# A change to a kernel

A Trainium2 kernel in Tile. Each change is traced through the code before it is run; then its result is given, and at the end why.

## The inputs

From the reference program:

~~~python
D_MODEL = 1024
BATCH = 1
SEQ = 1024
DEPTH = 1
HEAD_DIM = 64
ATTN_WIDTH = D_MODEL // 2
N_ATTN_HEADS = ATTN_WIDTH // HEAD_DIM
REC_WIDTH = D_MODEL - ATTN_WIDTH
REC_BLOCKS = 8
REC_BLOCK = REC_WIDTH // REC_BLOCKS
MIX_WIDTH = ATTN_WIDTH + REC_WIDTH
IN_WIDTH = 3 * ATTN_WIDTH + 2 * REC_WIDTH
REC_CONV = 4
LRU_C = 8.0
D_FF = 3 * D_MODEL
FFN_CONV = 3
WINDOW_DILATIONS = ((128, 1), (512, 4), (2048, 16))
BLOCK = 128
ROPE_THETA = 10000.0
EPS = 1e-6
NEG_INF = -1e30
kernel_name = "hybrid_dilated_attn_rglru_convffn"
_first_inputs = setup_inputs
_narrow_inputs = setup_inputs
~~~

The reference program's inputs, by name, type and shape:

~~~text
x: float32 [1, 1024, 1024]
positions: int32 [1, 1024]
g_mix: float32 [1, 1024]
w_in: float32 [1, 1024, 2560]
q_norm_g: float32 [1, 64]
k_norm_g: float32 [1, 64]
rec_conv_w: float32 [1, 4, 512]
rec_conv_b: float32 [1, 512]
w_rg: float32 [1, 8, 64, 64]
b_rg: float32 [1, 8, 64]
w_ig: float32 [1, 8, 64, 64]
b_ig: float32 [1, 8, 64]
lru_lambda: float32 [1, 512]
g_attn_out: float32 [1, 512]
g_rec_out: float32 [1, 512]
w_out: float32 [1, 1024, 1024]
g_ffn: float32 [1, 1024]
w_up: float32 [1, 1024, 6144]
ffn_conv_w: float32 [1, 3, 6144]
ffn_conv_b: float32 [1, 6144]
w_down: float32 [1, 3072, 1024]
~~~

## The kernel

This version passes the check below. Parts that the changes do not touch are left out, as marked.

~~~python
from contextlib import ExitStack
import concourse.bass as bass
import concourse.tile as tile
from concourse import mybir
from concourse._compat import with_exitstack
F32 = mybir.dt.float32
F32R = mybir.dt.float32r
I32 = mybir.dt.int32
AF = mybir.ActivationFunctionType
OP = mybir.AluOpType
AX = mybir.AxisListType
PSUM = bass.MemoryType.PSUM
P = 128
S = 1024
D = 1024
NK = D // P
NT = S // P
H = 8
HD = 64
W = 512
DFF = 3072
NF = DFF // P
EPS = 1e-6
MAGIC = 12582912.0
INV2PI = 0.15915494309189535
PI2_1 = 6.28125
PI2_2 = 0.0019350051879882812
PI2_3 = 3.019916050561733e-07
PI = 3.1415925
E1 = 2.718281828459045
V_GMIX, V_GFFN, V_GATT, V_GREC = 0, 8, 16, 20
V_RCW, V_RCB, V_BRG, V_BIG, V_LAM = 24, 40, 44, 48, 52
V_FCW, V_FCB = 56, 200
NVEC = 248
NW2 = 9
NRAW = 3
C_MASK, C_MID, C_ID, C_ONE, C_SEL, C_BLK, C_FREQ = 0, 512, 640, 768, 896, 1024, 1028
NCST = 1072
@with_exitstack
def layer_kernel(ctx, tc, xN, xP, pos, vec, qkg, cst, w_in, w_rg, w_ig, w_out, w_up, w_down, out):
    nc = tc.nc
    V, A, G, T = nc.vector, nc.scalar, nc.gpsimd, nc.tensor
    def pool(name, side="left", space=bass.MemoryType.SB):
        st = ctx.enter_context(ExitStack())
        p = st.enter_context(tc.tile_pool(name=name, bufs=1, space=space, side=side, reuse_waits="tile"))
        return p, st
    cp, _ = pool("cp")
    sp, _ = pool("sp")
    sp.tile([P, 8], F32, name="even")
    pw, _ = pool("pw")
    py, py_close = pool("py")
    dr = ctx.enter_context(tc.tile_pool(name="dr", bufs=1, space=bass.MemoryType.DRAM))
    edge, _ = pool("edge", "right")
    edge.tile([P, 120], F32, name="edge")
    pr, pr_close = pool("pr", "right")
    pa, pa_close = pool("pa", "right")
    pk, pk_close = pool("pk")
    ps, ps_close = pool("psA", space=PSUM)
    cur = [ps]
    nmm = [3]
    def big(p, tag, bufs, dt=F32):
        return p.tile([P, S], dt, name=tag, tag=tag, bufs=bufs)
    nw2 = [0]
    attn = [False]
    def w2():
        nw2[0] += 1
        second = nw2[0] % NW2 >= NW2 - 2 and not attn[0]
        t = pw.tile([P, 2, W], F32R, name="w2", tag="w2b" if second else "w2", bufs=2 if second else NW2 - 2)
        return t[:, 0, :], t[:, 1, :]
    def stg():
        return py.tile([P, 2, W], F32R, name="stg", tag="stg", bufs=2)
    def mm(name="mm"):
        return cur[0].tile([P, S], F32, name=name, tag="mm", bufs=nmm[0])
    def sm(name="sm"):
        return cur[0].tile([P, W], F32, name=name, tag="sm", bufs=2)
    def cols(n, name, bufs=2):
        return sp.tile([P, n], F32, name=name, tag=name, bufs=bufs)
    def load_piece(src):
        raw = pw.tile([P, W], F32, name="raw", tag="raw", bufs=NRAW)
        nc.sync.dma_start(out=raw, in_=src)
        return raw
    def split_piece(raw, get=None, eng=None):
        hi, lo = get or w2()
        A.activation(hi, raw, AF.Copy)
        (eng or V).tensor_tensor(lo, raw, hi.bitcast(F32), op=OP.subtract)
        return hi, lo
    def mm3(dst, wh, wl, xh, xl, first, last):
        T.matmul(dst, wh, xh, start=first, stop=False)
        T.matmul(dst, wh, xl, start=False, stop=False)
        T.matmul(dst, wl, xh, start=False, stop=last)
    CH = [slice(0, 512), slice(512, 1024)]
    def blocked(x):
        return x.rearrange("p (q r i) -> p q r i", r=4, i=32)
    def natural(x):
        return x.rearrange("p (q i r) -> p q r i", r=4, i=32)
    consts = cp.tile([P, NCST], F32, name="consts")
    onesr = cp.tile([P, P], F32R, name="onesr")
    vecs = cp.tile([P, NVEC], F32, name="vecs")
    qkgs = cp.tile([P, 2 * HD], F32, name="qkgs")
    posi = cp.tile([P, NT], I32, name="posi")
# ... lines 101 to 107 left out
    def vc(base, i):
        return vecs[:, base + i:base + i + 1]
    mh = cp.tile([P, 1], F32, name="mh")
    V.memset(mh, -0.5)
    warm = cp.tile([P, 1], F32, name="warm")
    A.activation(warm, mh, AF.Tanh)
    nc.sync.dma_start(out=vecs, in_=vec)
    def win_src(k, g):
        return w_in[k * P:(k + 1) * P, g * W:(g + 1) * W]
    xraw, wraw = [], []
    def load_x(k):
        x = big(pa, "xr", 4) if k < 4 else big(pr, "cv", 5)
        src = xP[k * P:(k + 1) * P, :]
        if k == 0:
            nc.sync.dma_start(out=x[:, CH[0]], in_=src[:, CH[0]])
            wraw.append(load_piece(win_src(k, 3)))
            nc.sync.dma_start(out=x[:, CH[1]], in_=src[:, CH[1]])
        else:
            nc.sync.dma_start(out=x, in_=src)
            if k in (3, 5):
                w = big(pr, "lt", 3).rearrange("p (a w) -> p a w", a=2)
                nc.sync.dma_start(out=w, in_=w_in[k * P:(k + 2) * P, 3 * W:4 * W].rearrange("(a p) w -> p a w", p=P))
                wraw.extend([w[:, 0, :], w[:, 1, :]])
            elif k not in (4, 6):
                wraw.append(load_piece(win_src(k, 3)))
        xraw.append(x)
    wz = big(pa, "ga", 4)
    V.memset(wz[:, 0:W], 0.0)
    wp = sm("warm")
    for _ in range(3):
        T.matmul(wp[:, 0:384], wz[:, 0:P], wz[:, 0:384], start=True, stop=True)
    for k in range(4):
        load_x(k)
    nc.sync.dma_start(out=consts, in_=cst)
    G.tensor_copy(onesr, ones)
    nc.sync.dma_start(out=qkgs, in_=qkg)
    nc.sync.dma_start(out=posi, in_=pos)
    def rstd_cols(src, n, scale, name, bufs=2):
        ms = cols(n, name + "_m", bufs)
        V.tensor_scalar(ms, src, scale, EPS, op0=OP.mult, op1=OP.add)
        r = cols(n, name, bufs)
        G.tensor_tensor(r, ms, mh.to_broadcast([P, n]), op=OP.pow)
        return r
    def stat_cols(s2, p=None):
        p = sm("stat") if p is None else p
        for t in range(NT):
            T.matmul(p[:, t:t + 1], s2[:, t * P:(t + 1) * P], ones[:, 0:1], start=True, stop=True)
        return p
    def dg_tile(dt=F32):
        return py.tile([P, W], dt, name="dg", tag="dg", bufs=2)
    def rows_of(r, dst, get=None, split=False):
        parts, dt, lhs = [r], F32, ones
        if split:
            rh = sp.tile([P, NT], F32R, name="rh", tag="rh", bufs=1)
            rl = cols(NT, "rlo", 1)
            V.tensor_copy(rh, r)
            V.tensor_tensor(rl, r, rh.bitcast(F32), op=OP.subtract)
            parts, dt, lhs = [rh.bitcast(F32), rl], F32R, onesr
        for c in range(2):
            p = (get or sm)("rows")
            for i, part in enumerate(parts):
# ... lines 169 to 171 left out
                T.matmul(p, lhs, dg, start=i == 0, stop=i == len(parts) - 1)
            A.activation(dst[:, CH[c]], p, AF.Copy)
    s2 = big(pa, "ga", 4)
    xh, xl = [], []
    for k in range(NK):
        xh.append(big(pk, "xa", 16, F32R))
        xl.append(big(pk, "xa", 16, F32R))
    wxr, wgr = [], []
    xr01 = [mm("xr0"), mm("xr1")]
    for k in range(NK):
        x = xraw[k]
        cs = CH if k == 0 else [slice(0, S)]
        for i, c in enumerate(cs):
            A.activation(xh[k][:, c], x[:, c], AF.Copy, scale=vc(V_GMIX, k))
            if i == 0:
                wxr.append(split_piece(wraw[k]))
            V.scalar_tensor_tensor(xl[k][:, c], x[:, c], vc(V_GMIX, k), xh[k][:, c].bitcast(F32),
                                   op0=OP.mult, op1=OP.subtract)
        if k + 4 < NK:
            load_x(k + 4)
# ... lines 192 to 195 left out
    for k in range(NK):
        if k == 0:
            A.activation(s2, xraw[k], AF.Square)
        else:
            sq = big(pa, "ga", 4)
            A.activation(sq, xraw[k], AF.Square)
            G.tensor_tensor(s2, s2, sq, op=OP.add)
    def proj_f(w, f, name):
        p = mm(name)
        for k in range(NK):
            for c in range(2):
                mm3(p[:, CH[c]], w[k][0][:, f * P:(f + 1) * P], w[k][1][:, f * P:(f + 1) * P],
                    xh[k][:, CH[c]], xl[k][:, CH[c]], k == 0, k == NK - 1)
        return p
    def rope_tables():
        n = NT * 32
        wk = big(pa, "ga", 4)
        ang, kf, r, c = (wk[:, i * n:(i + 1) * n] for i in range(4))
        posf = cols(NT, "posf", 1)
        V.tensor_copy(posf, posi)
        a3 = ang.rearrange("p (t j) -> p t j", j=32)
        V.tensor_tensor(a3, posf.unsqueeze(2).to_broadcast([P, NT, 32]),
                        freq.unsqueeze(1).to_broadcast([P, NT, 32]), op=OP.mult)
        V.tensor_scalar(kf, ang, INV2PI, MAGIC, op0=OP.mult, op1=OP.add)
        V.tensor_scalar(kf, kf, MAGIC, None, op0=OP.subtract)
        V.scalar_tensor_tensor(r, kf, -PI2_1, ang, op0=OP.mult, op1=OP.add)
        V.scalar_tensor_tensor(r, kf, -PI2_2, r, op0=OP.mult, op1=OP.add)
# ... lines 223 to 229 left out
        cos3 = kf.rearrange("p (t j) -> p t j", j=32)
        gs = cols(4 * HD, "gs", 1)
        V.tensor_scalar(gs[:, 0:64], qkgs[:, 0:64], -0.125, None, op0=OP.mult)
        V.tensor_copy(gs[:, 64:128], qkgs[:, 64:128])
        V.tensor_scalar(gs[:, 128:256], gs[:, 0:128], -1.0, None, op0=OP.mult)
        tabs = []
        for i in range(2):
# ... lines 237 to 239 left out
            def gb(o):
                return gs[:, o:o + 32].unsqueeze(1).to_broadcast([P, NT, 32])
            V.tensor_tensor(ta[:, :, 0:32], cos3, gb(i * 64), op=OP.mult)
            V.tensor_tensor(ta[:, :, 32:64], cos3, gb(i * 64 + 32), op=OP.mult)
            V.tensor_tensor(tb[:, :, 0:32], sin3, gb(128 + i * 64 + 32), op=OP.mult)
            V.tensor_tensor(tb[:, :, 32:64], sin3, gb(i * 64), op=OP.mult)
            tabs.append((ta, tb))
        return tabs
    gws = []
    for i, wsrc in enumerate((w_rg, w_ig)):
        gw = pw.tile([P, 4, P], F32, name="raw", tag="raw", bufs=NRAW)
# ... lines 251 to 254 left out
        gh, gl_ = (x.rearrange("p (f c) -> p f c", c=P) for x in (lambda t: (t[:, 0, :], t[:, 1, :]))(stg()))
        A.activation(gh, gw, AF.Copy)
        V.tensor_tensor(gl_, gw, gh.bitcast(F32), op=OP.subtract)
        gws.append((gh, gl_))
    pstat = stat_cols(s2)
    rcol = rstd_cols(pstat[:, 0:NT], NT, 1.0 / D, "rcol", 1)
    xr_ps = [xr01[0], xr01[1], proj_f(wxr, 2, "xr2")]
    rB = big(pa, "ga", 4)
# ... lines 263 to 268 left out
    base = cp.tile([P, 1], F32, name="base")
# ... lines 270 to 272 left out
    V.tensor_scalar(z, e1, 2.0, None, op0=OP.add)
    V.reciprocal(z, z)
    V.tensor_tensor(z, z, e1, op=OP.mult)
    V.tensor_tensor(z2, z, z, op=OP.mult)
    V.tensor_scalar(spt, z2, 1.0 / 17, 1.0 / 15, op0=OP.mult, op1=OP.add)
    for q in (13, 11, 9, 7, 5, 3, 1):
        V.tensor_tensor(spt, spt, z2, op=OP.mult)
        V.tensor_scalar(spt, spt, 1.0 / q, None, op0=OP.add)
    V.tensor_tensor(spt, spt, z, op=OP.mult)
    V.tensor_scalar(z, lam, -1.0, 0.0, op0=OP.mult, op1=OP.max)
    V.scalar_tensor_tensor(spt, spt, 2.0, z, op0=OP.mult, op1=OP.add)
    V.tensor_scalar(spt, spt, 2.0, None, op0=OP.mult)
# ... lines 285 to 292 left out
    def rec_evac(f, p):
        xs[f] = big(pa, "xr", 4)
        if f == 0:
            y = big(pr, "cv", 5)
            A.activation(y, p, AF.Copy)
            p = y
        V.tensor_tensor(natural(xs[f]), blocked(p), blocked(rB), op=OP.mult)
    def rec_conv(f):
        x, y = xs[f], big(pr, "cv", 5)
        A.activation(y, x, AF.Identity, bias=vc(V_RCB, f), scale=vc(V_RCW, 3 * 4 + f))
        for j in (1, 2, 3):
            V.scalar_tensor_tensor(y[:, j:], x[:, 0:S - j], vc(V_RCW, (3 - j) * 4 + f), y[:, j:],
                                   op0=OP.mult, op1=OP.add)
        hi, lo = big(pr, "cv", 5, F32R), big(pr, "cv", 5, F32R)
        A.activation(hi, y, AF.Copy)
        V.tensor_tensor(lo, y, hi.bitcast(F32), op=OP.subtract)
        xc[f] = (y, hi, lo)
    def rec_gates(f):
        y, hi, lo = xc[f]
        th = []
        for i in range(2):
            p = mm("gate")
            for c in range(2):
                mm3(p[:, CH[c]], gws[i][0][:, f, :], gws[i][1][:, f, :], hi[:, CH[c]], lo[:, CH[c]], True, True)
            t = big(pr, "lt", 3)
            A.activation(t, p, AF.Tanh, bias=hb[:, i * 4 + f:i * 4 + f + 1], scale=0.5)
            th.append(t)
        t, ti = th
        e = big(pr, "lt", 3)
        A.activation(e, t, AF.Exp, bias=ns4[:, f:f + 1], scale=ns4[:, f:f + 1])
        A.activation(t, t, AF.Tanh, bias=spt[:, f:f + 1], scale=spt[:, f:f + 1])
        A.activation(e, e, AF.Copy, bias=0.5, scale=0.5)
        V.scalar_tensor_tensor(ti, ti, 1.0, y, op0=OP.add, op1=OP.mult)
        V.tensor_tensor(e, e, t, op=OP.mult)
        A.activation(t, e, AF.Copy, bias=1.0, scale=-2.0)
        V.scalar_tensor_tensor(e, e, 1.0, e, op0=OP.subtract, op1=OP.mult)
        late[f] = (t, ti, e)
    def rec_scan(f):
        t, ti, e = late[f]
        A.activation(e, e, AF.Sqrt, scale=-1.0)
        V.tensor_tensor(ti, ti, e, op=OP.mult)
        V.tensor_tensor_scan(e, t, ti, 0.0, op0=OP.mult, op1=OP.add)
        A.activation(gl[f], gl[f], AF.Gelu_apprx_tanh)
        G.tensor_tensor(gl[f], gl[f], e, op=OP.mult)
    def gr_evac(f, p):
        g = big(py, "gl", 4)
        V.tensor_tensor(natural(g), blocked(p), blocked(rB), op=OP.mult)
        gl[f] = g
    def rec_norm():
# ... lines 342 to 347 left out
        pst = stat_cols(s2r)
        rr = rstd_cols(pst[:, 0:NT], NT, 1.0 / 512, "rrec", 1)
        rrB = big(pr, "cv", 5)
        rows_of(rr, rrB)
        for f in range(4):
            V.scalar_tensor_tensor(gl[f], gl[f], vc(V_GREC, f), rrB, op0=OP.mult, op1=OP.mult)
    def pieces(g):
        return [split_piece(load_piece(win_src(k, g)), eng=G if g == 1 and k % 2 else None) for k in range(NK)]
    def proj_t(w, tp, name):
        p = mm(name)
        for k in range(NK):
            for j in range(2):
                ts = slice((2 * tp + j) * P, (2 * tp + j + 1) * P)
                o = p[:, CH[j]]
                T.matmul(o, xh[k][:, ts], w[k][0], start=k == 0, stop=False)
                T.matmul(o, xl[k][:, ts], w[k][0], start=False, stop=False)
                T.matmul(o, xh[k][:, ts], w[k][1], start=False, stop=k == NK - 1)
        return p
    def qk_norm_rope(p, tp, tab, last=False):
        y, sq = big(pa, "xr", 4), big(pa, "ga", 4)
        for j in range(2):
            A.activation(y[:, CH[j]], p[:, CH[j]], AF.Copy, scale=rcol[:, 2 * tp + j:2 * tp + j + 1])
        A.activation(sq, y, AF.Square)
        y3 = y.rearrange("p (h d) -> p h d", d=HD)
        ss = cols(16, "ss")
        V.tensor_reduce(out=ss, in_=sq.rearrange("p (h d) -> p h d", d=HD), axis=AX.X, op=OP.add)
        r = rstd_cols(ss, 16, 1.0 / HD, "qkr")
        V.tensor_tensor(y3, y3, r.unsqueeze(2).to_broadcast([P, 16, HD]), op=OP.mult)
        ta, tb = tab
        for j in range(2):
# ... lines 378 to 383 left out
            V.tensor_tensor(yj, yj, ta[:, t:t + 1, :].to_broadcast([P, H, HD]), op=OP.mult)
        (V if last else G).tensor_tensor(y, y, sq, op=OP.add)
        return y
    stores = {n: [dr.tile([P, 2, S], F32R, name=f"{n}{f}") for f in range(4)] for n in "kq"}
    def to_feature(ys, half, name, get=None, bank=None, before=None):
        for f in range(4):
            if before:
                before(f)
            p = (bank or sm)("tr")
            for j in range(4):
                T.transpose(p[:, j * P:(j + 1) * P], ys[j // 2][:, (j % 2) * W + f * P:(j % 2) * W + (f + 1) * P], ident)
            st = (get or stg)()
            A.activation(st[:, 0, :], p, AF.Copy)
            V.tensor_tensor(st[:, 1, :], p, st[:, 0, :].bitcast(F32), op=OP.subtract)
            nc.scalar.dma_start(out=stores[name][f][:, :, CH[half]].bitcast(F32), in_=st.bitcast(F32))
    vs = [None] * NT
    def v_evac(p, t):
        v = big(pr, "cv" if t < 5 else "lt", 5 if t < 5 else 3, F32R).rearrange("p (h d) -> p h d", d=P)
        r = rcol[:, t:t + 1]
        pv_ = p.rearrange("p (h d) -> p h d", d=HD)
        A.activation(v[:, :, 0:HD], pv_, AF.Copy, scale=r)
        V.scalar_tensor_tensor(v[:, :, HD:P], pv_, r, v[:, :, 0:HD].bitcast(F32), op0=OP.mult, op1=OP.subtract)
        vs[t] = v
# ... lines 407 to 454 left out
    def split_big(src, hi, lo, g=None, eng=None):
        if g is None:
            A.activation(hi, src, AF.Copy)
            (eng or V).tensor_tensor(lo, src, hi.bitcast(F32), op=OP.subtract)
        else:
            A.activation(hi, src, AF.Copy, scale=g)
            V.scalar_tensor_tensor(lo, src, g, hi.bitcast(F32), op0=OP.mult, op1=OP.subtract)
    mixr = []
    x2d = [dr.tile([P, S], F32, name=f"x2d{t}") for t in range(NT)]
    def wo_src(f, c):
        return w_out[f * P:(f + 1) * P, c * W:(c + 1) * W]
    def wo_tile():
        return pb.tile([P, W], F32, name="wo", tag="wo", bufs=1)
    st3 = {}
    def stacks(h):
        f, r = h // 2, slice((h % 2) * 64, (h % 2 + 1) * 64)
        if h < 2:
            st3[h] = [big(pk, "xa", 16, F32R) if h else big(pq, "se", 3, F32R) for _ in range(3)]
            G.memset(st3[h][2][64:128, :].bitcast(F32), 0.0)
        qs, kd, kl = st3[h % 2]
        nc.gpsimd.dma_start(out=kd[0:64, :], in_=stores["k"][f][r, 0, :])
        nc.gpsimd.dma_start(out=kd[64:128, :], in_=stores["k"][f][r, 0, :])
        nc.gpsimd.dma_start(out=kl[0:64, :], in_=stores["k"][f][r, 1, :])
        nc.gpsimd.dma_start(out=qs[0:64, :], in_=stores["q"][f][r, 0, :])
        nc.gpsimd.dma_start(out=qs[64:128, :], in_=stores["q"][f][r, 1, :])
        return qs, kd, kl
    def tp_tile():
        return pb.tile([P, W], F32, name="t", tag="t", bufs=3)
    def swap_in(src):
        x = cols(16, "sx", 3)
        V.tensor_tensor(x.rearrange("p (c b) -> p c b", b=4), src.unsqueeze(2).to_broadcast([P, 4, 4]),
                        blk.unsqueeze(1).to_broadcast([P, 4, 4]), op=OP.mult)
        return x
    def swap_mm(x):
        p = tp_tile()
        T.matmul(p[:, 0:16], sel, x, start=True, stop=True)
        return p
    def swap_out(p):
        y = cols(16, "sy", 3)
        V.tensor_tensor(y.rearrange("p (c b) -> p c b", b=4), p[:, 0:16].rearrange("p (c b) -> p c b", b=4),
                        blk.unsqueeze(2).to_broadcast([P, 4, 4]), op=OP.mult)
        d = cols(4, "sd", 6)
        V.tensor_reduce(out=d, in_=y.rearrange("p (c b) -> p b c", b=4), axis=AX.X, op=OP.add)
        return d
    K0 = [0, 0, 0, 0, 3, 4, 4, 4]
    UNITS = [None, (0, 1), (2,), (3,), (4, 5), (6,), (7,)]
    GROUPS = [[(q, 0) for q in range(4)], [(q, 1) for q in range(1, 4)], [(2, 2), (3, 2), (3, 3), (4, 3)],
# ... lines 502 to 504 left out
    def head_start(h):
        if h % 2 == 0:
            ls[h // 2] = cols(16, "l")
        qm = pw.tile([P, W], F32R, name="qm", tag="raw", bufs=NRAW)
        (A.copy if h < 3 else G.tensor_copy)(qm.rearrange("p (r q i) -> p q r i", r=4, i=32), blocked(sts[h][0][:, CH[1]]))
        hd[h] = {"loc": {}, "nm": cols(8, "nm", 3), "nmm": cols(4, "nmm", 3), "lm": cols(4, "lm", 3), "qm": qm}
    def score(h, u):
        d = hd[h]
        qs, kd, kl = sts[h]
        p = pb.tile([P, W], F32, name="s", tag="s", bufs=2)
# ... lines 515 to 529 left out
    def mask_min(h, u):
        d = hd[h]
        p = d.pop(("s", u))
        x = pq.tile([P, W], F32, name="p", tag="pmid" if u == 0 else "p", bufs=2 if u == 0 else 6)
# ... lines 534 to 547 left out
    def all_min(h, u):
        if u >= 4:
            d = hd[h]
            q0, q1 = UNITS[u][0], UNITS[u][-1] + 1
            V.tensor_tensor(d["nm"][:, q0:q1], d["nm"][:, q0:q1], d["nmb"][:, q0 - 4:q1 - 4], op=OP.min)
    def row_exp(h, u):
        d = hd[h]
        for qb in UNITS[u]:
            x, c0, n = d["loc"][qb]
            i = qb * 2 + h % 2
            A.activation(x[:, c0:c0 + n], x[:, c0:c0 + n], AF.Exp, bias=d["nm"][:, qb:qb + 1], scale=-1.0,
                         accum_out=ls[h // 2][:, i:i + 1])
    def mid_exp(h, r):
        d = hd[h]
        c = slice(r * P, (r + 1) * P)
        A.activation(d["pm"][:, c], d["pm"][:, c], AF.Exp, bias=d["nmc"][:, r:r + 1], scale=-1.0,
                     accum_out=d["lm"][:, r:r + 1])
    def turn(h, g):
        d = hd[h]
        p = tp_tile()
        for n, (q, k) in enumerate(GROUPS[g]):
            x, c0 = (d["pm"], k * P) if q is None else (d["loc"][q][0], d["loc"][q][1] + (k - K0[q]) * P)
            T.transpose(p[:, n * P:(n + 1) * P], x[:, c0:c0 + P], ident)
        d["t", g] = p
    def p_hi(h, g):
        d, n = hd[h], len(GROUPS[g]) * P
        d["x", g] = w2()
        A.activation(d["x", g][0][:, 0:n], d["t", g][:, 0:n], AF.Copy)
    def p_lo(h, g):
        d, n = hd[h], len(GROUPS[g]) * P
        hi, lo = d["x", g]
        V.tensor_tensor(lo[:, 0:n], d.pop(("t", g))[:, 0:n], hi[:, 0:n].bitcast(F32), op=OP.subtract)
    def p_v(h, g):
        d = hd[h]
        def pv(k, g, a, n, c0, first=False, last=False):
            for m in range(2):
                T.matmul(d["o"][:, c0:c0 + n], vs[k][:, h, :], d["x", g][m][:, a:a + n],
                         start=first and m == 0, stop=last and m == 1)
        if g in (0, 3):
            d["o"] = pb.tile([P, W], F32, name="o", tag="o", bufs=2)
# ... lines 588 to 607 left out
    def out_copy(h):
        t = pw.tile([P, W], F32, name="ot", tag="raw", bufs=NRAW)
        A.activation(t[0:64, :], hd[h]["o"][64:128, :], AF.Copy)
        hd[h]["ot"] = (hd[h]["o"], t)
    def out_add(h, c):
        f, i = h // 2, h % 2
        o, t = hd[h].pop("ot")
        if i == 0 and c == 0:
            af[f] = big(pk, "xa", 16)
        V.tensor_tensor(natural(af[f][i * 64:(i + 1) * 64, CH[c]]), blocked(o[0:64, :]), blocked(t[0:64, :]), op=OP.add)
    def swap_l(h):
        lb = swap_out(hd[h]["x3"])
        l4 = ls[h // 2].rearrange("p (q i) -> p i q", i=2)[:, h % 2, 4:8]
        V.tensor_tensor(l4, l4, lb, op=OP.add)
    lbs = {}
    def inv_l(f, cs=range(2)):
        if cs[0] == 0:
            lbs["r"] = cols(16, "rl")
            V.reciprocal(lbs["r"], ls[f])
        rl = lbs["r"]
        for c in cs:
            lbs[c] = dg_tile()
            V.tensor_copy(lbs[c].rearrange("p (a d) -> p a d", d=HD), rl[:, c * 8:(c + 1) * 8].unsqueeze(2).to_broadcast([P, 8, HD]))
    def inv_turn(c):
        p = tp_tile()
        for j in range(4):
            T.transpose(p[:, j * P:(j + 1) * P], lbs[c][:, j * P:(j + 1) * P], ident)
        lbs[c] = p
    def inv_mul(f, c):
        a = natural(af[f][:, CH[c]])
        V.tensor_tensor(a, a, blocked(lbs.pop(c)), op=OP.mult)
    def inv_sq(f, c):
        if f == 0:
            if c == 0:
                s2a.append(big(pk, "xa", 16))
            A.activation(s2a[0][:, CH[c]], af[f][:, CH[c]], AF.Square)
        else:
            sq = dg_tile()
            A.activation(sq, af[f][:, CH[c]], AF.Square)
            G.tensor_tensor(s2a[0][:, CH[c]], s2a[0][:, CH[c]], sq, op=OP.add)
    def mix_r(f):
        mixr.append((big(pk, "xa", 16, F32R), big(pk, "xa", 16, F32R)))
        A.activation(mixr[f][0], gl[f], AF.Copy)
    def mix_r_lo(f):
        V.tensor_tensor(mixr[f][1], gl[f], mixr[f][0].bitcast(F32), op=OP.subtract)
    def mix_a(f):
        n = 2 * f
        t = [big(pr, "cv" if n + m < 5 else "lt", 5 if n + m < 5 else 3, F32R) for m in range(2)]
        mixa.append(t)
        split_big(af[f], *t, g=vc(V_GATT, f))
    fl = {}
    fw, fraw = {}, {}
    def fill_weights(c, f):
        fraw[c, f] = load_piece(wo_src(4 + f, c))
    def fill_weights2(c, f):
        t = pw.tile([P, 2, W], F32, name="wr", tag="w2", bufs=NW2 - 2)
        for i in range(2):
            nc.sync.dma_start(out=t[:, i, :], in_=wo_src(4 + f + i, c))
            fraw[c, f + i] = t[:, i, :]
    def fill_split(c, f):
        t = big(py, "gl", 4, F32R)
        fw[f] = split_piece(fraw.pop((c, f)), (t[:, 0:W], t[:, W:2 * W]))
    def fill_load(n):
        c, t = divmod(n, NT)
        fl[n] = pq.tile([P, W], F32, name="xf", tag="xf", bufs=2)
        nc.sync.dma_start(out=fl[n], in_=xN[t * P:(t + 1) * P, CH[c]])
    def fill_mm(n, part):
        t = n % NT
        if part == 0:
            fl["p", n] = wo_tile() if n < 14 else pb.tile([P, W], F32, name="wf", tag="s", bufs=2)
        for i in range(4 * part, 4 * part + 4):
            f, m = divmod(i, 3)
            x, w = ((0, 0), (1, 0), (0, 1))[m]
            T.matmul(fl["p", n], mixr[f][x][:, t * P:(t + 1) * P], fw[f][w], start=i == 0, stop=i == 11)
    def fill_add(n):
        c, t = divmod(n, NT)
        x = fl.pop(n)
        V.tensor_tensor(x, x, fl.pop(("p", n)), op=OP.add)
        nc.sync.dma_start(out=x2d[t][:, CH[c]], in_=x)
    fo, wa = {}, {}
    def wa_load(f, c):
        wa[f, c] = load_piece(wo_src(f, c))
    def wa_split(f, c):
        t = pw.tile([P, 2, W], F32R, name="wa", tag="w2b", bufs=2) if (f, c) in ((2, 1), (3, 1)) else None
        wa[f, c] = split_piece(wa[f, c], t is not None and (t[:, 0, :], t[:, 1, :]))
    def wo_mm(p, t, f, c):
        w = wa[f, c]
        ts = slice(t * P, (t + 1) * P)
        for m, (x, k) in enumerate(((0, 0), (1, 0), (0, 1))):
            T.matmul(p, mixa[f][x][:, ts], w[k], start=f == 0 and m == 0, stop=f == 3 and m == 2)
    def first_mm(i, f, c):
        if (i, c) not in fo:
            fo[i, c] = pb.tile([P, W], F32, name="wa", tag=("s", "o" if c else "wo")[i == 0], bufs=2 if i or c else 1)
        wo_mm(fo[i, c], i, f, c)
    v4 = []
    def v_stream():
        ps4 = [tp_tile(), wo_tile()] + [pb.tile([P, W], F32, name="o", tag="o", bufs=2) for _ in range(2)]
        ps4 = [ps4[i] for i in (0, 2, 3, 1)]
        for k in range(NK):
            for j in (1, 2, 3, 0):
                ts = slice((4 + j) * P, (5 + j) * P)
                for n, (x, w) in enumerate(((xh[k], wv[k][0]), (xl[k], wv[k][0]), (xh[k], wv[k][1]))):
                    T.matmul(ps4[j], x[:, ts], w, start=k == 0 and n == 0, stop=k == NK - 1 and n == 2)
                    yield
        v4.extend(ps4)
    def run(gen, n):
        for _ in range(n):
            if next(gen, 0) == 0:
                break
    yv = []
    def y_load(r):
        y = stg() if r < 2 else pw.tile([P, 2, W], F32R, name="yv", tag="w2b", bufs=2)
        y = y.rearrange("p a w -> p (a w)")
        for k in range(4):
            nc.gpsimd.dma_start(out=y[32 * k:32 * (k + 1), :], in_=vs[k][32 * r:32 * (r + 1)].rearrange("p h d -> p (h d)"))
        yv.append(y.rearrange("p (h d) -> p h d", d=P))
    NS, V0, VN = 7, 51, 5
    ENG = {mybir.EngineType.PE, mybir.EngineType.DVE, mybir.EngineType.Activation, mybir.EngineType.Pool}
    vgen = v_stream()
    with tc.manual_schedule(engines={mybir.EngineType.PE}):
        to_feature(ys, 1, "q", lambda: big(pa, "ga", 4, F32R).rearrange("p (a w) -> p a w", a=2),
                   lambda n: tp_tile(), lambda f: run(vgen, (3, 0, 3, 3)[f]))
    pa_close.close()
    pq, pq_close = pool("pq", "right")
    pq.tile([P, W], F32, name="p", tag="p", bufs=6)
    pq.tile([P, W], F32, name="p", tag="pmid", bufs=2)
    with tc.manual_schedule(engines=ENG):
# ... lines 735 to 737 left out
        for step in range(-NS, H * NS):
# ... lines 739 to 789 left out
            if rest and t == 0:
                fill_add(2 * R - 1)
            hu = (R, 6) if t == 0 else (n, t - 1)
            if 0 <= hu[0] < H:
                mask_min(*hu)
# ... lines 795 to 825 left out
            if rest and R % 2 == 0:
                f = R // 2 - 1
                if t == 2:
                    inv_l(f, range(2) if R == 6 else [0])
                if t == 4 or t == 5 and R == 6:
                    inv_mul(f, t - 4)
# ... lines 832 to 878 left out
        R = H - 1
# ... lines 880 to 914 left out
        wa_split(3, 1)
        ra = rstd_cols(pstat[:, 0:NT], NT, 1.0 / 512, "ra", 1)
        for i in range(2):
            first_mm(i, 2, 1)
        for i in range(2):
            for c in range(2):
                first_mm(i, 3, c)
    attn[0] = False
    pk_close.close()
    pq_close.close()
    py_close.close()
    HK, AR = NK // 2, 6
    B11, B21, B22, T1, T2, T3, T4 = range(7)
    px, px_close = pool("px")
    th = {i: [px.tile([P, HK, W], F32R, name=f"t{n}{i}") for n in "hl"] for i in (B11, B21, T2, T1, T3, B22)}
    pt, pt_close = pool("pt")
    t4 = pt.tile([P, HK, W], F32, name="t4")
    x2f = [dr.tile([P, S], F32, name=f"x2f{t}") for t in range(NT)]
    def xh_tile(name):
        return pt.tile([P, S], F32, name=name, tag="xh", bufs=3)
    def col(t):
        return slice(t % HK * P, (t % HK + 1) * P)
    def wo_in(t):
        x = xh_tile("x2")
        nc.sync.dma_start(out=x, in_=x2d[t])
        return x
    def wo_out(t, x, ps2):
        h = xh_tile("h2")
        for c in range(2):
            V.scalar_tensor_tensor(x[:, CH[c]], ps2[c], ra[:, t:t + 1], x[:, CH[c]], op0=OP.mult, op1=OP.add)
        ss = cols(1, "ssf")
        A.activation(h, x, AF.Square, accum_out=ss)
        nc.scalar.dma_start(out=x2f[t], in_=x)
        rf = rstd_cols(ss, 1, 1.0 / D, "rf")
        A.activation(h, x, AF.Copy, scale=rf)
        return h
    def put(i, src, t):
        hi, lo = (x[:, :, col(t)] for x in th[i])
        A.activation(hi, src, AF.Copy)
        V.tensor_tensor(lo, src, hi.bitcast(F32), op=OP.subtract)
    def tb(tag, name):
        pl, n = (pw, NRAW) if tag == "raw" else (pt, 3)
        return pl.tile([P, W], F32, name=name, tag=tag, bufs=n).rearrange("p (k s) -> p k s", k=HK)
    def turned(h, half, tag):
        p = bank("tr")
        for k in range(HK):
            T.transpose(p[:, k * P:(k + 1) * P], h[:, (half * HK + k) * P:(half * HK + k + 1) * P], ident)
        b = tb(tag, "b")
        g = vecs[:, V_GFFN + half * HK:V_GFFN + (half + 1) * HK].unsqueeze(2).to_broadcast([P, HK, P])
        V.tensor_tensor(b, p.rearrange("p (k s) -> p k s", k=HK), g, op=OP.mult)
        return b
    def minus(out, a, i, t, first=True):
        hi, lo = (x[:, :, col(t)].bitcast(F32) for x in th[i])
        for x in (hi, lo):
            G.tensor_tensor(out, a, x, op=OP.subtract)
            a = out
    def right_factors(h, t):
        if t < HK:
            put(B11, turned(h, 0, "raw"), t)
            put(B21, turned(h, 1, "bt"), t)
            return
        b12, b22 = turned(h, 0, "raw"), turned(h, 1, "raw")
        t1 = tb("bt", "t1")
        minus(t1, b12, B11, t)
        put(B22, b22, t)
        t3 = tb("bt", "t3")
        V.tensor_tensor(t3, b22, b12, op=OP.subtract)
        t2 = tb("raw", "t2")
        V.tensor_tensor(t2, b22, t1, op=OP.subtract)
        put(T2, t2, t)
        put(T1, t1, t)
        put(T3, t3, t)
        minus(t4[:, :, col(t)], t2, B21, t)
    ORDER = (0, 1, 4, 2, 5, 3, 6, 7)
    xi = [wo_in(0), wo_in(1)]
    hs = [wo_out(0, xi[0], [fo[0, 0], fo[0, 1]])]
    xi.append(wo_in(ORDER[2]))
    hs.append(wo_out(1, xi[1], [fo[1, 0], fo[1, 1]]))
    psb_close.close()
    ps, ps_close = pool("psC", space=PSUM)
    def bank(name):
        return ps.tile([P, W], F32, name=name, tag="bk", bufs=8)
    for n in range(NT):
        if n + 2 < NT:
            p = [bank("wo") for _ in range(2)]
            for f in range(4):
                for c in range(2):
                    wo_mm(p[c], ORDER[n + 2], f, c)
        right_factors(hs[n], ORDER[n])
        if n + 2 < NT:
            if n + 3 < NT:
                xi.append(wo_in(ORDER[n + 3]))
            hs.append(wo_out(ORDER[n + 2], xi[n + 2], p))
    pr_close.close()
    pt_close.close()
    pm, pm_close = pool("pm", "right")
    pm.tile([P, W], F32, name="aw", tag="ar", bufs=AR)
    th[T4] = [pm.tile([P, HK, W], F32R, name=f"t{n}6") for n in "hl"]
    A.activation(th[T4][0], t4, AF.Copy, scale=-1.0)
    V.scalar_tensor_tensor(th[T4][1], t4, -1.0, th[T4][0].bitcast(F32), op0=OP.mult, op1=OP.subtract)
    pu, pu_close = pool("pu")
    g_d = [dr.tile([P, S], F32, name=f"g{ft}") for ft in range(NF)]
    P1, P2, P3, P4, P5, P6, P7 = range(1, 8)
    RIGHT = {P1: B11, P2: B21, P3: B22, P4: T4, P5: T1, P6: T2, P7: T3}
    aw, ws, acc, us = {}, {}, {}, {}
    def load_w(i, n):
        c, up = n % 2, n // 2
        a = (pw if up else pm).tile([P, W], F32, name="aw", tag="raw" if up else "ar", bufs=NRAW if up else AR)
        nc.sync.dma_start(out=a, in_=w_up[up * NF + i, :, CH[c]])
        return a
    def left_factor(i, n):
        a = aw.setdefault(i, [])
        if n in (P1, P2):
            a.append(load_w(i, len(a)))
        if n == P6:
            a11, a12 = a
            a21, a22 = (load_w(i, 2 + j) for j in range(2))
            s1 = pw.tile([P, W], F32, name="s1", tag="raw", bufs=NRAW)
            G.tensor_tensor(s1, a21, a22, op=OP.add)
            G.tensor_tensor(a21, a11, a21, op=OP.subtract)
            V.tensor_tensor(a11, s1, a11, op=OP.subtract)
            V.tensor_tensor(a12, a12, a11, op=OP.subtract)
            aw[i] = {P6: a11, P3: a12, P7: a21, P4: a22, P5: s1}
        ws[i, n] = split_piece(a[-1] if n in (P1, P2) else aw[i][n])
    def product(i, n):
        b = {P1: "y", P6: "y", P7: "y", P4: "y", P2: "x", P5: "z", P3: "z"}[n]
        first = n in (P1, P2, P5)
        if first:
            acc[i, b] = bank(b)
        wh, wl = ws.pop((i, n))
        xh_, xl_ = th[RIGHT[n]]
        for k in range(HK):
            q = slice(k * P, (k + 1) * P)
            for m, (w, x) in enumerate(((wh, xh_), (wh, xl_), (wl, xh_))):
                T.matmul(acc[i, b], w[:, q], x[:, k, :], start=first and k == 0 and m == 0,
                         stop=k == HK - 1 and m == 2, skip_group_check=not first)
    def u_tile():
        return pu.tile([P, S], F32, name="u", tag="u", bufs=4)
    def after(i, n):
        y, x, z = (acc.get((i, b)) for b in "yxz")
        if n == P1:
            us[i] = [u_tile()]
        if n == P7:
            us[i].append(u_tile())
        u1, u2 = (us[i] + [None])[:2]
        if n == P1:
            A.activation(u1[:, CH[0]], y, AF.Copy)
        if n == P2:
            V.tensor_tensor(u1[:, CH[0]], u1[:, CH[0]], x, op=OP.add)
        if n == P6:
            A.activation(u1[:, CH[1]], y, AF.Copy)
        if n == P7:
            A.activation(u2[:, CH[1]], y, AF.Copy)
            V.tensor_tensor(u2[:, CH[1]], u2[:, CH[1]], z, op=OP.add)
        if n == P4:
            A.activation(u2[:, CH[0]], y, AF.Copy)
        if n == P3:
            V.tensor_tensor(u1[:, CH[1]], u1[:, CH[1]], z, op=OP.add)
    def ffn_conv(u, ft):
        y = pu.tile([P, S], F32, name="yg", tag="yg", bufs=2) if ft < NF else pm.tile([P, S], F32, name="yu")
        A.activation(y, u, AF.Identity, bias=vc(V_FCB, ft), scale=vc(V_FCW, 2 * 48 + ft))
        for j in (1, 2):
            V.scalar_tensor_tensor(y[:, j:], u[:, 0:S - j], vc(V_FCW, (2 - j) * 48 + ft), y[:, j:],
                                   op0=OP.mult, op1=OP.add)
        return y
    def gated(i):
        u1, u2 = us.pop(i)
        yu = ffn_conv(u2, NF + i)
        yg = ffn_conv(u1, i)
        A.activation(yg, yg, AF.Gelu_apprx_tanh)
        G.tensor_tensor(yg, yg, yu, op=OP.mult)
        nc.gpsimd.dma_start(out=g_d[i], in_=yg)
    def step_up(i, n):
        if i < NF:
            left_factor(i, n)
            product(i, n)
            after(i, n)
    AHEAD = 3
    for i in range(AHEAD):
        step_up(i, P1)
        step_up(i, P2)
    for i in range(NF):
        for d, n in ((0, P6), (0, P5), (0, P7), (1, P1), (0, P4), (1, P2), (0, P3)):
            if d == 0 or i + 1 >= AHEAD:
                step_up(i + d, n)
        gated(i)
    pm_close.close()
    pu_close.close()
    px_close.close()
    pd, _ = pool("pd")
    pd.tile([P, W], F32, name="gr", tag="gr", bufs=6)
    pd.tile([P, W], F32, name="dr", tag="dr", bufs=6)
    pd.tile([P, 2, W], F32, name="gs", tag="gs", bufs=8)
    SETS = [range(a, b) for a, b in ((0, 2), (2, 4), (4, 8), (8, 12), (12, 16), (16, 20), (20, 24))]
    def down_load(hh, ft):
        g = pd.tile([P, W], F32, name="gr", tag="gr", bufs=6)
        nc.sync.dma_start(out=g, in_=g_d[ft][:, CH[hh]])
        ws2 = []
        for c in range(2):
            r = pd.tile([P, W], F32, name="dr", tag="dr", bufs=6)
            nc.sync.dma_start(out=r, in_=w_down[ft * P:(ft + 1) * P, CH[c]])
            ws2.append(r)
        gs_ = pd.tile([P, 2, W], F32R, name="gs", tag="gs", bufs=8)
        split_piece(g, (gs_[:, 0, :], gs_[:, 1, :]))
        for c in range(2):
            w = None
            if (hh, ft) >= (0, 4):
                t = pd.tile([P, 2, W], F32R, name="wd", tag="wd", bufs=14)
                w = t[:, 0, :], t[:, 1, :]
            ws2[c] = split_piece(ws2[c], w)
        return gs_, ws2
    for hh in range(2):
        dn = {}
        for fts in SETS:
            ld = {ft: down_load(hh, ft) for ft in fts}
            for j in range(HK):
                for c in range(2):
                    if fts[0] == 0:
                        dn[j, c] = bank("dn")
                    for ft in fts:
                        gs_, ww = ld[ft]
                        q = slice(j * P, (j + 1) * P)
                        for m, (x, k) in enumerate(((0, 0), (1, 0), (0, 1))):
                            T.matmul(dn[j, c], gs_[:, x, q], ww[c][k], start=ft == 0 and m == 0,
                                     stop=ft == NF - 1 and m == 2)
                    if fts[-1] == NF - 1:
                        t = hh * HK + j
                        x = pd.tile([P, W], F32, name="xo", tag="xo", bufs=4)
                        nc.sync.dma_start(out=x, in_=x2f[t][:, CH[c]])
                        V.tensor_tensor(x, x, dn[j, c], op=OP.add)
                        nc.scalar.dma_start(out=out[t * P:(t + 1) * P, CH[c]], in_=x)
def _consts():
    import numpy as np
    c = np.zeros((P, NCST), np.float32)
    s = np.arange(S)
    tok = s // P * P + s % 32 * 4 + s % P // 32
    def logc(delta):
        cnt = ((delta >= 0) & (delta <= 128)).astype(np.int64)
        cnt += (delta >= 0) & (delta <= 512) & (delta % 4 == 0)
        cnt += (delta >= 0) & (delta <= 2048) & (delta % 16 == 0)
        return np.where(cnt > 0, -np.log(np.maximum(cnt, 1)), 1e30)
    c[:, C_MASK:C_MASK + 4 * P] = logc(tok[384:512, None] - tok[None, 0:512])
    g = np.arange(P)
    mid = logc(512 + 4 * (g[:, None] - g[None, :]))
    mid[0:32, 96:128] = 1e30
    c[:, C_MID:C_MID + P] = mid
    c[:, C_SEL:C_SEL + P] = g[:, None] % 32 == g[None, :] % 32
    c[:, C_BLK:C_BLK + 4] = g[:, None] // 32 == np.arange(4)[None, :]
    c[:, C_ID:C_ID + P] = np.eye(P)
    c[:, C_ONE:C_ONE + P] = 1.0
    c[:, C_FREQ:C_FREQ + 32] = (np.float32(10000.0) ** (-np.arange(32, dtype=np.float32) / np.float32(32)))[None, :]
    return c
def kernel(**inputs):
    import numpy as np
    import concourse.bacc as bacc
    from concourse.bass_utils import run_bass_kernel_spmd
    a = {k: np.asarray(v) for k, v in inputs.items()}
    def col(v):
        v = v.reshape(-1, P)
        return np.ascontiguousarray(v.T)
    vec = np.concatenate([
        col(a["g_mix"][0]), col(a["g_ffn"][0]), col(a["g_attn_out"][0]), col(a["g_rec_out"][0]),
        col(a["rec_conv_w"][0]), col(a["rec_conv_b"][0]), col(a["b_rg"][0]), col(a["b_ig"][0]),
        col(a["lru_lambda"][0]), col(a["ffn_conv_w"][0]), col(a["ffn_conv_b"][0])], axis=1)
    qkg = np.broadcast_to(np.concatenate([a["q_norm_g"][0], a["k_norm_g"][0]])[None, :], (P, 2 * HD))
    ins = {
        "xN": a["x"][0],
        "xP": a["x"][0].T.reshape(D, NT, 32, 4).transpose(0, 1, 3, 2).reshape(D, S),
        "pos": a["positions"][0].reshape(NT, 32, 4).transpose(0, 2, 1).reshape(NT, P).T,
        "vec": vec,
        "qkg": qkg,
        "cst": _consts(),
        "w_in": a["w_in"][0],
        "w_rg": a["w_rg"][0],
        "w_ig": a["w_ig"][0],
        "w_out": a["w_out"][0],
        "w_up": a["w_up"][0].reshape(8, P, 48, P).transpose(2, 1, 0, 3).reshape(48, P, 1024),
        "w_down": a["w_down"][0],
    }
    ins = {k: np.ascontiguousarray(v) for k, v in ins.items()}
    nc = bacc.Bacc("TRN2", target_bir_lowering=False, num_devices=1)
    arrays, args = {}, []
    for k, v in ins.items():
        arrays[f"in_{k}_dram"] = v
        args.append(nc.dram_tensor(f"in_{k}_dram", v.shape, mybir.dt.from_np(v.dtype), kind="ExternalInput").ap())
    args.append(nc.dram_tensor("out_0_dram", (S, D), F32, kind="ExternalOutput").ap())
    with tile.TileContext(nc, schedule_with_timeline_sim=True) as tc:
        layer_kernel(tc, *args)
    r = run_bass_kernel_spmd(nc, [arrays], core_ids=[0])
    return np.ascontiguousarray(r.results[0]["out_0_dram"])[None]
~~~

## The check

Each version is built for the chip and then run in the instruction-level simulator with its race detector on. The run must end, and the outputs must be finite and agree with the reference within bounds. A version can fail by a data race, a semaphore race, a deadlock, NaN or inf, wrong values, a read of memory that it has not written, or a refusal by the build. The simulator fills memory that was never written with NaN and refuses most reads of bytes that still belong to an earlier tile. Tile gives a tile its slot at its first write; tiles of one tag take their slots in the order in which the code first writes them, while other ready work may be reordered; a deadlock over slots is found when the kernel is built. The race detector takes semaphore waits and drains, with what follows from them, as order. Queue order serves between TensorE's matmuls and transposes, except in the row-tile case below; on another engine it does not order a compute instruction's write after an earlier compute instruction's read, whatever the distance. It also counts as data races, when nothing orders them, two engines on one PSUM bank and 32-partition quadrant, reads included; two matmuls from different row tiles of one tiling mode into one bank and quadrant; and two Pool instructions in which different Q7 cores both read or both write the same 16 partitions, the cores being counted from each operand's start partition. A wait on an engine's compute instruction covers its earlier compute instructions. Most reads of SBUF or PSUM bytes last written under another tensor's name are refused, padding included.

## Change 1, to the kernel above

~~~diff
--- before.py
+++ after.py
@@ -32,8 +32,8 @@
 V_RCW, V_RCB, V_BRG, V_BIG, V_LAM = 24, 40, 44, 48, 52
 V_FCW, V_FCB = 56, 200
 NVEC = 248
-NW2 = 9
-NRAW = 3
+NW2 = 11
+NRAW = 5
 C_MASK, C_MID, C_ID, C_ONE, C_SEL, C_BLK, C_FREQ = 0, 512, 640, 768, 896, 1024, 1028
 NCST = 1072
 @with_exitstack
@@ -992,30 +992,12 @@
     hs.append(wo_out(1, xi[1], [fo[1, 0], fo[1, 1]]))
     psb_close.close()
     ps, ps_close = pool("psC", space=PSUM)
-    def bank(name):
-        return ps.tile([P, W], F32, name=name, tag="bk", bufs=8)
-    for n in range(NT):
-        if n + 2 < NT:
-            p = [bank("wo") for _ in range(2)]
-            for f in range(4):
-                for c in range(2):
-                    wo_mm(p[c], ORDER[n + 2], f, c)
-        right_factors(hs[n], ORDER[n])
-        if n + 2 < NT:
-            if n + 3 < NT:
-                xi.append(wo_in(ORDER[n + 3]))
-            hs.append(wo_out(ORDER[n + 2], xi[n + 2], p))
-    pr_close.close()
-    pt_close.close()
-    pm, pm_close = pool("pm", "right")
-    pm.tile([P, W], F32, name="aw", tag="ar", bufs=AR)
-    th[T4] = [pm.tile([P, HK, W], F32R, name=f"t{n}6") for n in "hl"]
-    A.activation(th[T4][0], t4, AF.Copy, scale=-1.0)
-    V.scalar_tensor_tensor(th[T4][1], t4, -1.0, th[T4][0].bitcast(F32), op0=OP.mult, op1=OP.subtract)
-    pu, pu_close = pool("pu")
+    def bank(name, tag="z"):
+        return ps.tile([P, W], F32, name=name, tag=tag, bufs=2 if tag == "z" else 3)
     g_d = [dr.tile([P, S], F32, name=f"g{ft}") for ft in range(NF)]
     P1, P2, P3, P4, P5, P6, P7 = range(1, 8)
     RIGHT = {P1: B11, P2: B21, P3: B22, P4: T4, P5: T1, P6: T2, P7: T3}
+    AHEAD = 3
     aw, ws, acc, us = {}, {}, {}, {}
     def load_w(i, n):
         c, up = n % 2, n // 2
@@ -1025,8 +1007,13 @@
     def left_factor(i, n):
         a = aw.setdefault(i, [])
         if n in (P1, P2):
+            if i < AHEAD:
+                ws[i, n] = split_piece(load_piece(w_up[i, :, CH[n == P2]]))
+                return
             a.append(load_w(i, len(a)))
         if n == P6:
+            if i < AHEAD:
+                a.extend(load_w(i, j) for j in range(2))
             a11, a12 = a
             a21, a22 = (load_w(i, 2 + j) for j in range(2))
             s1 = pw.tile([P, W], F32, name="s1", tag="raw", bufs=NRAW)
@@ -1040,7 +1027,7 @@
         b = {P1: "y", P6: "y", P7: "y", P4: "y", P2: "x", P5: "z", P3: "z"}[n]
         first = n in (P1, P2, P5)
         if first:
-            acc[i, b] = bank(b)
+            acc[i, b] = bank(b, b)
         wh, wl = ws.pop((i, n))
         xh_, xl_ = th[RIGHT[n]]
         for k in range(HK):
@@ -1048,6 +1035,37 @@
             for m, (w, x) in enumerate(((wh, xh_), (wh, xl_), (wl, xh_))):
                 T.matmul(acc[i, b], w[:, q], x[:, k, :], start=first and k == 0 and m == 0,
                          stop=k == HK - 1 and m == 2, skip_group_check=not first)
+    ENGS = {mybir.EngineType.PE}
+    with tc.manual_schedule(engines=ENGS):
+        for n in range(NT):
+            if n + 2 < NT:
+                p = [bank("wo", b) for b in "yx"]
+                for f in range(4):
+                    for c in range(2):
+                        wo_mm(p[c], ORDER[n + 2], f, c)
+            if n == NT - 3:
+                for m in (P1, P2):
+                    left_factor(0, m)
+            right_factors(hs[n], ORDER[n])
+            if n + 2 < NT:
+                if n + 3 < NT:
+                    xi.append(wo_in(ORDER[n + 3]))
+                hs.append(wo_out(ORDER[n + 2], xi[n + 2], p))
+            i = n - (NT - 3)
+            if i >= 0:
+                for m in (P1, P2):
+                    product(i, m)
+                if i + 1 < AHEAD:
+                    for m in (P1, P2):
+                        left_factor(i + 1, m)
+    pr_close.close()
+    pt_close.close()
+    pm, pm_close = pool("pm", "right")
+    pm.tile([P, W], F32, name="aw", tag="ar", bufs=AR)
+    th[T4] = [pm.tile([P, HK, W], F32R, name=f"t{n}6") for n in "hl"]
+    A.activation(th[T4][0], t4, AF.Copy, scale=-1.0)
+    V.scalar_tensor_tensor(th[T4][1], t4, -1.0, th[T4][0].bitcast(F32), op0=OP.mult, op1=OP.subtract)
+    pu, pu_close = pool("pu")
     def u_tile():
         return pu.tile([P, S], F32, name="u", tag="u", bufs=4)
     def after(i, n):
@@ -1089,57 +1107,65 @@
             left_factor(i, n)
             product(i, n)
             after(i, n)
-    AHEAD = 3
+    early = {}
+    def down_load(hh, ft):
+        pre = hh == 0 and ft < 2
+        pl, tg, n = (pm, "ar", AR) if pre else (pd[0], "gr", 6)
+        g = pl.tile([P, W], F32, name="gr", tag=tg, bufs=n)
+        nc.sync.dma_start(out=g, in_=g_d[ft][:, CH[hh]])
+        ws2 = []
+        for c in range(2):
+            r = pl.tile([P, W], F32, name="dr", tag=tg if pre else "dr", bufs=n)
+            nc.sync.dma_start(out=r, in_=w_down[ft * P:(ft + 1) * P, CH[c]])
+            ws2.append(r)
+        gs = w2() if pre else None
+        if not pre:
+            t = pd[0].tile([P, 2, W], F32R, name="gs", tag="gs", bufs=8)
+            gs = t[:, 0, :], t[:, 1, :]
+        split_piece(g, gs)
+        for c in range(2):
+            w = None
+            if (hh, ft) >= (0, 4):
+                t = pd[0].tile([P, 2, W], F32R, name="wd", tag="wd", bufs=14)
+                w = t[:, 0, :], t[:, 1, :]
+            ws2[c] = split_piece(ws2[c], w)
+        return gs, ws2
+    pd = []
     for i in range(AHEAD):
-        step_up(i, P1)
-        step_up(i, P2)
+        after(i, P1)
+        after(i, P2)
     for i in range(NF):
         for d, n in ((0, P6), (0, P5), (0, P7), (1, P1), (0, P4), (1, P2), (0, P3)):
             if d == 0 or i + 1 >= AHEAD:
                 step_up(i + d, n)
+            if i == NF - 1 and n in (P5, P7):
+                early[n == P7] = down_load(0, n == P7)
         gated(i)
     pm_close.close()
     pu_close.close()
     px_close.close()
-    pd, _ = pool("pd")
-    pd.tile([P, W], F32, name="gr", tag="gr", bufs=6)
-    pd.tile([P, W], F32, name="dr", tag="dr", bufs=6)
-    pd.tile([P, 2, W], F32, name="gs", tag="gs", bufs=8)
+    pd.append(pool("pd")[0])
+    for tag, n in (("gr", 6), ("dr", 6)):
+        pd[0].tile([P, W], F32, name=tag, tag=tag, bufs=n)
+    pd[0].tile([P, 2, W], F32, name="gs", tag="gs", bufs=8)
     SETS = [range(a, b) for a, b in ((0, 2), (2, 4), (4, 8), (8, 12), (12, 16), (16, 20), (20, 24))]
-    def down_load(hh, ft):
-        g = pd.tile([P, W], F32, name="gr", tag="gr", bufs=6)
-        nc.sync.dma_start(out=g, in_=g_d[ft][:, CH[hh]])
-        ws2 = []
-        for c in range(2):
-            r = pd.tile([P, W], F32, name="dr", tag="dr", bufs=6)
-            nc.sync.dma_start(out=r, in_=w_down[ft * P:(ft + 1) * P, CH[c]])
-            ws2.append(r)
-        gs_ = pd.tile([P, 2, W], F32R, name="gs", tag="gs", bufs=8)
-        split_piece(g, (gs_[:, 0, :], gs_[:, 1, :]))
-        for c in range(2):
-            w = None
-            if (hh, ft) >= (0, 4):
-                t = pd.tile([P, 2, W], F32R, name="wd", tag="wd", bufs=14)
-                w = t[:, 0, :], t[:, 1, :]
-            ws2[c] = split_piece(ws2[c], w)
-        return gs_, ws2
     for hh in range(2):
         dn = {}
         for fts in SETS:
-            ld = {ft: down_load(hh, ft) for ft in fts}
+            ld = {ft: early[ft] if hh == 0 and ft in early else down_load(hh, ft) for ft in fts}
             for j in range(HK):
                 for c in range(2):
                     if fts[0] == 0:
-                        dn[j, c] = bank("dn")
+                        dn[j, c] = bank("dn", "yyyxxxzz"[2 * j + c])
                     for ft in fts:
                         gs_, ww = ld[ft]
                         q = slice(j * P, (j + 1) * P)
                         for m, (x, k) in enumerate(((0, 0), (1, 0), (0, 1))):
-                            T.matmul(dn[j, c], gs_[:, x, q], ww[c][k], start=ft == 0 and m == 0,
+                            T.matmul(dn[j, c], gs_[x][:, q], ww[c][k], start=ft == 0 and m == 0,
                                      stop=ft == NF - 1 and m == 2)
                     if fts[-1] == NF - 1:
                         t = hh * HK + j
-                        x = pd.tile([P, W], F32, name="xo", tag="xo", bufs=4)
+                        x = pd[0].tile([P, W], F32, name="xo", tag="xo", bufs=4)
                         nc.sync.dma_start(out=x, in_=x2f[t][:, CH[c]])
                         V.tensor_tensor(x, x, dn[j, c], op=OP.add)
                         nc.scalar.dma_start(out=out[t * P:(t + 1) * P, CH[c]], in_=x)
@@ -1192,7 +1218,7 @@
         "w_down": a["w_down"][0],
     }
     ins = {k: np.ascontiguousarray(v) for k, v in ins.items()}
-    nc = bacc.Bacc("TRN2", target_bir_lowering=False, num_devices=1)
+    nc = bacc.Bacc("TRN2", target_bir_lowering=False, num_devices=1, dynamic_dma_scratch_size=4096)
     arrays, args = {}, []
     for k, v in ins.items():
         arrays[f"in_{k}_dram"] = v
~~~

### Trace

1. The hunks, in order.
 - `NW2` 9→11, `NRAW` 3→5: tag `w2` goes from 7 to 9 slots of 4 KiB, `raw` from 3 to 5 of 2 KiB, and the tag rotation in `w2()` goes from modulo 9 to modulo 11.
 - `bank`: one tag `bk` of 8 becomes `y` 3, `x` 3, `z` 2. The wo/right-factor loop and the opening of pm/pu move down. `AHEAD` moves up.
 - `left_factor`: for i<3, P1/P2 load through `raw`, and P6 loads a11/a12 into `ar`.
 - `product`: bank tag b.
 - The wo loop runs under a manual PE schedule, with products P1/P2 of i=0..2 inside it.
 - `down_load` moves up. Feature tiles 0 and 1 load early through `ar` and `w2()`. `pd` becomes a list, `gs` a pair of views, and dn banks are named by "yyyxxxzz".
 - `Bacc` gets `dynamic_dma_scratch_size=4096`.

2. Space. Does pw still fit? Growth is 2·4096 + 2·2048 = 12288 bytes per partition, live for the whole kernel. The Trainium skill's SBUF page gives a 16 KiB descriptor scratch by default; 16384 − 4096 = 12288 bytes come back. The two cancel exactly, so every peak that fitted still fits. In PSUM, 3+3+2 = 8 banks of 2 KiB, as with `bk`.

3. The smaller scratch serves Pool-queue DMAs. Could one outgrow it? The printed ones are `stacks` (64 rows of 4 KiB), `y_load` (32 rows of 4 KiB) and `g_d[i]` (128 rows of 4 KiB, about 9 descriptors per engine and side by the skill's DMA page). All rows are contiguous, so counts are small. The skill does not give the ring's capacity for a 4 KiB scratch; at 16 bytes per descriptor these DMAs are tiny.

4. The `w2` rotation before attention. Seven plus two slots formed a window of nine consecutive calls; now nine plus two form eleven. wxr is calls 1..8, all tag w2; calls 9 and 10 are w2b; call 11 is w2. Each call now waits on an older call than before.
 If xr, gr, q, k and v are five sets of 8, the v weights are calls 33..40. Modulo 9 that gave 6,7,8,0..4: two in w2b, six of seven in w2, one w2 free. Modulo 11 it gives 0..7: eight of nine in w2, again one free for `p_hi`, and both w2b are free of v weights. Under the manual attention order the free count starts equal and ends larger (9 against 7). The call order itself is partly in left-out lines.

5. PE order in the new loop. ORDER = 0,1,4,2,5,3,6,7. At n=0 PE runs wo_mm for row tile 4 into y,x, then the transposes of hs[0]. `xh` has 3 slots, first written as x, x, h0, x, h1: h1 waits for h0, which the n=0 transposes release, and wo_mm at n=0 needs no h1. The bank is read by `V.scalar_tensor_tensor` into x, not into h, so banks drain independently of `xh`. At n=1 the same holds with h2 waiting on hs[1]. No cycle.

6. Do products read finished factors? At n=5 `right_factors(hs[5], 3)` puts column block 3 of B11 and B21; blocks 0, 1, 2 were put at n=0, 1, 3. `product(0, P1)` and `(0, P2)` come after it in the code, so all 512 columns are written first. For i=1 and 2 at n=6 and 7 the same operands serve.

7. Bank slots. Tag y: six wo tiles (n=0..5), then three products held to `after`. The last wo tile is freed by V in `wo_out`, which depends on no later PE work; the third product can then take it. Tag x is alike. `turned` uses z with 2 slots, each drained by one V multiply. After the loop, P5 opens z for each i and P3 closes it. At i=2, P1 of i=3 needs a fourth y while y[2] is held; y[0] and y[1] are free by then, so 3 suffice. Each product has its own bank and `start` is set only on its first matmul, so the bank-wide clearing of written bits that the skill's PSUM page describes touches no other open group.

8. Slots for the early weights. `left_factor(0, ·)` at n=5 follows the last wo_mm in the code, and its product follows it in PE order, so the eight wa tiles held in w2/w2b are released by PE work ahead of the product. `raw` writes run L0, L0, b(3), L1, L1, b12, b22, t2, L2, L2, b12, b22, t2. At n=6, three live right-factor tiles fit, and each L tile leaves once its split has a w2 slot, which asks only for wo_mm at n=5 or an earlier product. No wait points forward.

9. Names and values. `CH[n == P2]` picks half 0 for P1 and half 1 for P2, matching `load_w(i, 0/1)`. For i<3 `a` stays `[]` until P6 extends it with two loads, so `a11, a12 = a` unpacks two. `pm` is bound before any `load_w`. `after(i, P1)` and `after(i, P2)` are written after pu opens and before P6 accumulates, so u1 half 0 gets P1 alone plus P2. u tiles: three u1 plus u2 of i=0 make 4 of 4; `gated(0)` frees two before the next.

10. t4 is read after `pt_close`, and pu then covers pt. That order of lines is unchanged, pu's tiles are written after the T4 reads in the code, and pools wait per tile on release. mixa's last read is wo_mm at n=5, before pm's tiles.

11. Early down loads at i=23. `early[n == P7]` has keys False and True, equal to 0 and 1, so `ft in early` finds them; `False * P` is 0 and `True * P` is 128. g_d[0] and g_d[1] were stored many trips before, and Tile tracks the DRAM tiles. `ar` has 6 slots: three for each early ft, next to a11/a12, all left by splits. `pd[0]` is not evaluated when `pre` holds.

12. w2 calls from there: 3 early, P7, 3 early, P4, P3, then 4 for ft 2 and 3, thirteen in all. Could calls 12 and 13 stick? If calls 1 and 2 were w2b, they wait for ft 0's views, released by the matmuls of SETS[0] = 0..1, which use only early data. Those precede in the code and need only the eight banks, freed as P3 and P4 finish. So no cycle. `gs_[x][:, q]` indexes the pair: x=0 hi, x=1 lo. "yyyxxxzz"[2j+c] gives 3, 3, 2, equal to the slots.

13. Weighing. No access loses its order or its writer. The riskiest new one is product(0, P1) placed in a fixed PE order inside the wo loop; it is closed by `right_factors(hs[n], ORDER[n])` completing block 3 just before, and by the w2 release through wo_mm at n=5. What remains is the exact space balance, the small scratch and the left-out attention lines. The forecast is a pass.

Verdict before the run: it passes the check (chance of passing: 84 in 100).

### Result

The version passed the check.

## Why change 1 passed

A near version deadlocked:

~~~text
DeadlockException: Deadlock detected!
Tile dn_8079 (needed by I-8080, InstMatmult from kernel.py::1164) is waiting for a slot of tag 'z' of pool 'psC' (bufs=2); all of that tag's slots are held by dn_8065, dn_8072.
Tile xo_8959 (needed by I-8960, InstDMACopy from kernel.py::1169) is waiting for a slot of tag 'xo' (without tag= or offset=, a tile's tag is its name) of pool 'pd' (bufs=4); all of that tag's slots are held by xo_8895, xo_8911, xo_8927, xo_8943.
[cut]
~~~

From that version to this one:

~~~diff
--- before.py
+++ after.py
@@ -1157,5 +1157,5 @@
                 for c in range(2):
                     if fts[0] == 0:
-                        dn[j, c] = bank("dn")
+                        dn[j, c] = bank("dn", "yyyxxxzz"[2 * j + c])
                     for ft in fts:
                         gs_, ww = ld[ft]
~~~

The place most easily broken is the down projection. `bank` now splits PSUM into tags: `bufs=2 if tag == "z" else 3`. For each `hh` the loop opens eight accumulators `dn[j, c]` in the first set, and each stays open until `if fts[-1] == NF - 1`, so eight slots must be live at once.

With `bank("dn")` all eight take the default tag `z`, which has two slots. The near version's message shows this: `dn_8079` waits for tag `z`, whose slots are held by `dn_8065` and `dn_8072`. Those two cannot be freed: their last matmuls come in the last set, and the eight `gs` slots do not reach that far, since each `gs` tile stays held until all eight `dn` tiles have used it, and the first set's remaining six have no slot. The `xo` line in the message fits this: its four slots are held by tiles whose adds need finished `dn` banks, likely a consequence.

`bank("dn", "yyyxxxzz"[2 * j + c])` spreads the eight over `y` 3, `x` 3, `z` 2, exactly the slots there are. For `hh` = 1 the same tags come free as each first-half tile is read by its add into `x`.

The rule, that a tag's tiles share its `bufs` slots, comes from the code's counts and the message. The near version's fault is found at build time, so no program reaches a chip.

The trace in hindsight. Step 12 decided it, with step 2's 3+3+2 = 8: `"yyyxxxzz"[2j+c] gives 3, 3, 2, equal to the slots`. The final step ranks a different access, product(0, P1), as riskiest; the near version's run shows the `dn` tags as one real risk, which step 12 had closed.

Two reasons are false, though their conclusions stand. Step 5 says that banks drain independently of `xh`, but `x` is itself a tile of tag `xh`: a bank's add waits for that tile's slot, which comes free through transposes earlier in the PE order, so there is still no cycle. Step 7 says that each product has its own bank and that `start` is set on its first matmul, but P1, P6, P7 and P4 share the `y` bank and P5 and P3 share `z`; only P1, P2 and P5 open a bank and set `start`, so no open group is cleared. Recount: pw grows 2·4096 + 2·2048 = 12288, equal to 16384 − 4096; thirteen `w2()` calls is right.

Step 4 guesses the call order (`If xr, gr, q, k and v are five sets of 8`) and rests on left-out lines. Step 3 leaves the scratch capacity open; the pass settles the space balance and slot order for the build and simulator, not the 4 KiB ring on a chip (not run).

To carry over. When one shared PSUM tag is split into several, count at each later use how many tiles of each tag are open at once, and compare that with the tag's `bufs`, including callers that take the default tag.
